# First small pass of the experts: when the leftover rows' gate and up products are computed, with the raw weight release and the scalar engine's wait that go with it

A Trainium2 kernel in raw Bass, reviewed for correctness before it was run.

## The reference

~~~python
import math
import jax, jax.numpy as jnp
from jax import lax
import numpy as np
D_MODEL = 1024
BATCH = 1
SEQ = 512
DEPTH = 2
CHUNK = 64
Q_BLOCK = 128
EPS = 1e-6
ROPE_THETA = 10000.0
CONV_DIM = D_MODEL
CONV_W = 3
SSD_HEADS = 16
SSD_HEAD_DIM = 64
SSD_DIM = SSD_HEADS * SSD_HEAD_DIM
SSD_GROUPS = 2
SSD_STATE = 64
SSD_CONV_W = 4
SSD_CONV_DIM = SSD_DIM + 2 * SSD_GROUPS * SSD_STATE
IN_EVEN = 3 * CONV_DIM + SSD_DIM + SSD_CONV_DIM + SSD_HEADS
MIX_EVEN = CONV_DIM + SSD_DIM
DIFF_HEADS = 8
DIFF_HEAD_DIM = 64
D_FF = 2816
N_EXPERTS = 8
TOP_K = 2
MOE_BLOCK = 128
N_EVEN = (DEPTH + 1) // 2
N_ODD = DEPTH // 2
kernel_name = "hybrid_conv_ssd_diffattn_moe_trunk"
def rmsnorm(x, g):
    xf = x.astype(jnp.float32)
    xf = xf * lax.rsqrt(jnp.mean(xf * xf, axis=-1, keepdims=True) + EPS)
    return (xf * g.astype(jnp.float32)).astype(x.dtype)
def causal_dwconv(x, w):
    k, c = w.shape
    return lax.conv_general_dilated(
        x, w.astype(x.dtype)[:, None, :], window_strides=(1,), padding=[(k - 1, 0)],
        dimension_numbers=("NWC", "WIO", "NWC"), feature_group_count=c)
def swiglu(x, w_gate, w_up, w_down):
    return (jax.nn.silu(x @ w_gate) * (x @ w_up)) @ w_down
def ssd_scan(x, dt, a, bm, cm):
    b, s, g, r, p = x.shape
    n = bm.shape[-1]
    nc = s // CHUNK
    x = x.reshape(b, nc, CHUNK, g, r, p)
    dt = dt.reshape(b, nc, CHUNK, g, r)
    bm = bm.reshape(b, nc, CHUNK, g, n)
    cm = cm.reshape(b, nc, CHUNK, g, n)
    xdt = x * dt[..., None]
    a_cs = jnp.cumsum(jnp.moveaxis(dt * a, 2, -1), axis=-1)
    idx = jnp.arange(CHUNK)
    tri = idx[:, None] >= idx[None, :]
    seg = a_cs[..., :, None] - a_cs[..., None, :]
    decay = jnp.exp(jnp.where(tri, seg, -jnp.inf))
    cb = jnp.einsum("bclgn,bcsgn->bcgls", cm, bm)
    y_diag = jnp.einsum("bcgrls,bcsgrp->bclgrp", cb[:, :, :, None] * decay, xdt)
    decay_states = jnp.exp(a_cs[..., -1:] - a_cs)
    xw = xdt * jnp.moveaxis(decay_states, -1, 2)[..., None]
    states = jnp.einsum("bclgn,bclgrp->bcgrpn", bm, xw)
    chunk_decay = jnp.exp(a_cs[..., -1])
    def step(h, inp):
        st, dec = inp
        return h * dec[..., None, None] + st, h
    h0 = jnp.zeros((b, g, r, p, n), x.dtype)
    _, prev = lax.scan(step, h0, (jnp.moveaxis(states, 1, 0), jnp.moveaxis(chunk_decay, 1, 0)))
    prev = jnp.moveaxis(prev, 0, 1)
    y_off = jnp.einsum("bclgn,bcgrpn->bclgrp", cm, prev) * jnp.moveaxis(jnp.exp(a_cs), -1, 2)[..., None]
    return (y_diag + y_off).reshape(b, s, g, r, p)
def conv_ssd_mixer(h, w_in, conv_w, ssd_conv_w, ssd_conv_b, dt_bias, a_log, d_skip, ssd_norm_g, w_out):
    b, s, _ = h.shape
    proj = h @ w_in
    cuts = np.cumsum([CONV_DIM, CONV_DIM, CONV_DIM, SSD_DIM, SSD_CONV_DIM]).tolist()
    bg, cg, hv, z, xbc, dt_raw = jnp.split(proj, cuts, axis=-1)
    y_a = bg * causal_dwconv(cg * hv, conv_w)
    xbc = jax.nn.silu(causal_dwconv(xbc, ssd_conv_w) + ssd_conv_b.astype(xbc.dtype))
    xs, bm, cm = jnp.split(xbc, [SSD_DIM, SSD_DIM + SSD_GROUPS * SSD_STATE], axis=-1)
    r = SSD_HEADS // SSD_GROUPS
    f32 = jnp.float32
    dt = jax.nn.softplus(dt_raw.astype(f32) + dt_bias.astype(f32))
    a = -jnp.exp(a_log.astype(f32))
    xs5 = xs.astype(f32).reshape(b, s, SSD_GROUPS, r, SSD_HEAD_DIM)
    y = ssd_scan(xs5, dt.reshape(b, s, SSD_GROUPS, r), a.reshape(SSD_GROUPS, r),
                 bm.astype(f32).reshape(b, s, SSD_GROUPS, SSD_STATE),
                 cm.astype(f32).reshape(b, s, SSD_GROUPS, SSD_STATE))
    y = y + d_skip.astype(f32).reshape(SSD_GROUPS, r)[:, :, None] * xs5
    y = y.reshape(b, s, SSD_DIM) * jax.nn.silu(z.astype(f32))
    yg = y.reshape(b, s, SSD_GROUPS, SSD_DIM // SSD_GROUPS)
    yg = yg * lax.rsqrt(jnp.mean(yg * yg, axis=-1, keepdims=True) + EPS)
    y_b = (yg.reshape(b, s, SSD_DIM) * ssd_norm_g.astype(f32)).astype(h.dtype)
    return jnp.concatenate([y_a, y_b], axis=-1) @ w_out
def rope_tables(seq):
    inv = 1.0 / (ROPE_THETA ** (jnp.arange(0, DIFF_HEAD_DIM, 2, dtype=jnp.float32) / DIFF_HEAD_DIM))
    ang = jnp.arange(seq, dtype=jnp.float32)[:, None] * inv[None, :]
    return jnp.cos(ang), jnp.sin(ang)
def apply_rope(x, cos, sin):
    xf = x.astype(jnp.float32)
    half = xf.shape[-1] // 2
    x1, x2 = xf[..., :half], xf[..., half:]
    c, s_ = cos[None, :, None, :], sin[None, :, None, :]
    return jnp.concatenate([x1 * c - x2 * s_, x2 * c + x1 * s_], axis=-1).astype(x.dtype)
def diff_attention(h, w_qkv, q_norm, k_norm, lam_q1, lam_k1, lam_q2, lam_k2, sub_norm, w_o, lambda_init, cos, sin):
    b, s, _ = h.shape
    q, k, v = jnp.split(h @ w_qkv, 3, axis=-1)
    q = apply_rope(rmsnorm(q.reshape(b, s, 2 * DIFF_HEADS, DIFF_HEAD_DIM), q_norm), cos, sin)
    k = apply_rope(rmsnorm(k.reshape(b, s, 2 * DIFF_HEADS, DIFF_HEAD_DIM), k_norm), cos, sin)
    v = v.reshape(b, s, DIFF_HEADS, 2 * DIFF_HEAD_DIM)
    q = jnp.transpose(q, (0, 2, 1, 3))
    k = jnp.transpose(k, (0, 2, 1, 3))
    v = jnp.transpose(v, (0, 2, 1, 3))
    f32 = jnp.float32
    lam = (jnp.exp(jnp.sum(lam_q1.astype(f32) * lam_k1.astype(f32)))
           - jnp.exp(jnp.sum(lam_q2.astype(f32) * lam_k2.astype(f32))) + lambda_init)
    scale = 1.0 / math.sqrt(DIFF_HEAD_DIM)
    outs = []
    for q0 in range(0, s, Q_BLOCK):
        q1 = q0 + Q_BLOCK
        qb, kb, vb = q[:, :, q0:q1], k[:, :, :q1], v[:, :, :q1]
        sc = jnp.einsum("bhqd,bhkd->bhqk", qb, kb).astype(f32) * scale
        qpos = jnp.arange(q0, q1)
        kpos = jnp.arange(q1)
        mask = (kpos[None, :] // CHUNK) <= (qpos[:, None] // CHUNK)
        p = jax.nn.softmax(jnp.where(mask, sc, -jnp.inf), axis=-1)
        p = p.reshape(b, DIFF_HEADS, 2, Q_BLOCK, q1)
        a = p[:, :, 0] - lam * p[:, :, 1]
        outs.append(jnp.einsum("bhqk,bhkd->bhqd", a.astype(v.dtype), vb))
    o = jnp.concatenate(outs, axis=2)
    o = rmsnorm(o, sub_norm) * (1.0 - lambda_init)
    o = jnp.transpose(o, (0, 2, 1, 3)).reshape(b, s, DIFF_HEADS * 2 * DIFF_HEAD_DIM)
    return o @ w_o
def moe_swiglu(h, w_router, w_gate_e, w_up_e, w_down_e):
    b, s, d = h.shape
    t = b * s
    xf = h.reshape(t, d)
    logits = (xf @ w_router).astype(jnp.float32)
    top_logit, top_idx = lax.top_k(logits, TOP_K)
    gates = jax.nn.softmax(top_logit, axis=-1)
    flat_e = top_idx.reshape(-1)
    flat_tok = jnp.repeat(jnp.arange(t, dtype=jnp.int32), TOP_K)
    flat_g = gates.reshape(-1)
    order = jnp.argsort(flat_e)
    se, st, sg = flat_e[order], flat_tok[order], flat_g[order]
    counts = jnp.bincount(flat_e, length=N_EXPERTS)
    starts = jnp.cumsum(counts) - counts
    padded = (counts + MOE_BLOCK - 1) // MOE_BLOCK * MOE_BLOCK
    pends = jnp.cumsum(padded)
    pstarts = pends - padded
    n_assign = t * TOP_K
    dest = pstarts[se] + (jnp.arange(n_assign) - starts[se])
    cap = n_assign + N_EXPERTS * MOE_BLOCK
    n_blocks = cap // MOE_BLOCK
    slot_tok = jnp.full((cap,), t, jnp.int32).at[dest].set(st)
    slot_gate = jnp.zeros((cap,), jnp.float32).at[dest].set(sg)
    block_e = jnp.minimum(jnp.searchsorted(pends, jnp.arange(n_blocks) * MOE_BLOCK, side="right"), N_EXPERTS - 1)
    xpad = jnp.concatenate([xf, jnp.zeros((1, d), xf.dtype)], axis=0)
    xb = xpad[slot_tok].reshape(n_blocks, MOE_BLOCK, d)
    def expert_block(args):
        xblk, e = args
        return swiglu(xblk, w_gate_e[e], w_up_e[e], w_down_e[e])
    yb = lax.map(expert_block, (xb, block_e)).reshape(cap, d)
    out = jnp.zeros((t + 1, d), jnp.float32).at[slot_tok].add(yb.astype(jnp.float32) * slot_gate[:, None])
    return out[:t].astype(h.dtype).reshape(b, s, d)
def setup_inputs(seed: int = 0) -> dict:
    key = jax.random.key(seed)
    ks = iter(jax.random.split(key, 48))
    f32 = jnp.float32
    def normal(shape, scale):
        return jax.random.normal(next(ks), shape, f32) * scale
    def gain(shape):
        return 1.0 + normal(shape, 0.02)
    D, F, E = D_MODEL, D_FF, N_EXPERTS
    dt0 = jnp.exp(jax.random.uniform(next(ks), (N_EVEN, SSD_HEADS), f32) * (math.log(0.1) - math.log(0.001)) + math.log(0.001))
    inp = {
        "x": normal((BATCH, SEQ, D), 1.0),
        "even_norm_mix": gain((N_EVEN, D)),
        "even_w_in": normal((N_EVEN, D, IN_EVEN), D ** -0.5),
        "even_conv_w": normal((N_EVEN, CONV_W, CONV_DIM), CONV_W ** -0.5),
        "ssd_conv_w": normal((N_EVEN, SSD_CONV_W, SSD_CONV_DIM), SSD_CONV_W ** -0.5),
        "ssd_conv_b": normal((N_EVEN, SSD_CONV_DIM), 0.02),
        "ssd_dt_bias": dt0 + jnp.log(-jnp.expm1(-dt0)),
        "ssd_a_log": jnp.log(jax.random.uniform(next(ks), (N_EVEN, SSD_HEADS), f32, 1.0, 16.0)),
        "ssd_d": gain((N_EVEN, SSD_HEADS)),
        "ssd_norm_g": gain((N_EVEN, SSD_DIM)),
        "even_w_out": normal((N_EVEN, MIX_EVEN, D), MIX_EVEN ** -0.5),
        "even_norm_ffn": gain((N_EVEN, D)),
        "ffn_w_gate": normal((N_EVEN, D, F), D ** -0.5),
        "ffn_w_up": normal((N_EVEN, D, F), D ** -0.5),
        "ffn_w_down": normal((N_EVEN, F, D), F ** -0.5),
        "odd_norm_mix": gain((N_ODD, D)),
        "attn_w_qkv": normal((N_ODD, D, 3 * D), D ** -0.5),
        "attn_q_norm": gain((N_ODD, DIFF_HEAD_DIM)),
        "attn_k_norm": gain((N_ODD, DIFF_HEAD_DIM)),
        "attn_lambda_q1": normal((N_ODD, DIFF_HEAD_DIM), 0.1),
        "attn_lambda_k1": normal((N_ODD, DIFF_HEAD_DIM), 0.1),
        "attn_lambda_q2": normal((N_ODD, DIFF_HEAD_DIM), 0.1),
        "attn_lambda_k2": normal((N_ODD, DIFF_HEAD_DIM), 0.1),
        "attn_sub_norm": gain((N_ODD, 2 * DIFF_HEAD_DIM)),
        "attn_w_o": normal((N_ODD, D, D), D ** -0.5),
        "odd_norm_ffn": gain((N_ODD, D)),
        "moe_w_router": normal((N_ODD, D, E), D ** -0.5),
        "moe_w_gate": normal((N_ODD, E, D, F), D ** -0.5),
        "moe_w_up": normal((N_ODD, E, D, F), D ** -0.5),
        "moe_w_down": normal((N_ODD, E, F, D), F ** -0.5),
    }
    return inp
def reference(x, even_norm_mix, even_w_in, even_conv_w, ssd_conv_w, ssd_conv_b, ssd_dt_bias, ssd_a_log,
              ssd_d, ssd_norm_g, even_w_out, even_norm_ffn, ffn_w_gate, ffn_w_up, ffn_w_down,
              odd_norm_mix, attn_w_qkv, attn_q_norm, attn_k_norm, attn_lambda_q1, attn_lambda_k1,
              attn_lambda_q2, attn_lambda_k2, attn_sub_norm, attn_w_o, odd_norm_ffn,
              moe_w_router, moe_w_gate, moe_w_up, moe_w_down):
    cos, sin = rope_tables(x.shape[1])
    for layer in range(DEPTH):
        i = layer // 2
        if layer % 2 == 0:
            h = rmsnorm(x, even_norm_mix[i])
            x = x + conv_ssd_mixer(h, even_w_in[i], even_conv_w[i], ssd_conv_w[i], ssd_conv_b[i],
                                   ssd_dt_bias[i], ssd_a_log[i], ssd_d[i], ssd_norm_g[i], even_w_out[i])
            h = rmsnorm(x, even_norm_ffn[i])
            x = x + swiglu(h, ffn_w_gate[i], ffn_w_up[i], ffn_w_down[i])
        else:
            lambda_init = 0.8 - 0.6 * math.exp(-0.3 * layer)
            h = rmsnorm(x, odd_norm_mix[i])
            x = x + diff_attention(h, attn_w_qkv[i], attn_q_norm[i], attn_k_norm[i], attn_lambda_q1[i],
                                   attn_lambda_k1[i], attn_lambda_q2[i], attn_lambda_k2[i], attn_sub_norm[i],
                                   attn_w_o[i], lambda_init, cos, sin)
            h = rmsnorm(x, odd_norm_ffn[i])
            x = x + moe_swiglu(h, moe_w_router[i], moe_w_gate[i], moe_w_up[i], moe_w_down[i])
    return x
_drawn_inputs = setup_inputs
def setup_inputs(seed=0):
    import zlib
    import numpy as np
    out = dict(_drawn_inputs(seed))
    spreads = {}
    factors = {'ssd_norm_g': 2.799,
     'even_norm_ffn': 2.736,
     'attn_q_norm': 3.157,
     'attn_k_norm': 4.298,
     'attn_lambda_q1': 3.038,
     'attn_lambda_k1': 3.929,
     'attn_lambda_k2': 3.842,
     'attn_sub_norm': 21.672,
     'odd_norm_ffn': 8.0}
    for name, (base, spread) in spreads.items():
        noise = np.random.default_rng([zlib.crc32(name.encode()), seed]).standard_normal(out[name].shape)
        drawn = base * np.exp(spread * noise) if base else spread * noise
        out[name] = __import__('jax').numpy.asarray(drawn.astype(out[name].dtype))
    for name, factor in factors.items():
        out[name] = (out[name] * factor).astype(out[name].dtype)
    return out
~~~

## The kernel before

This version passed the check below.

Parts that the change does not touch are left out, as marked.

~~~python
import math
import numpy as np
import concourse.bass as bass
from concourse import mybir
F32 = mybir.dt.float32
F32R = mybir.dt.float32r
BF16 = mybir.dt.bfloat16
I32 = mybir.dt.int32
U32 = mybir.dt.uint32
ALU = mybir.AluOpType
ACT = mybir.ActivationFunctionType
AX = mybir.AxisListType
P = 128
D = 1024
SEQ = 512
NT = SEQ // P
KD = D // P
EPS = 1e-6
LINE = 1024
INFO = 8
ROW = D + INFO
NO_TOKEN = 1024.0
SSD_HEADS, SSD_HD, SSD_N = 16, 64, 64
GROUP_HEADS = SSD_HEADS // 2
XBC_TILES = (D + 4 * SSD_N) // P
COL_CG, COL_HV, COL_Z, COL_XBC = D, 2 * D, 3 * D, 4 * D
COL_END = 4 * D + XBC_TILES * P + SSD_HEADS
HEADS, HD = 16, 64
PAIRS = HEADS // 2
SCALE = 1.0 / math.sqrt(HD)
LAMBDA_INIT = 0.8 - 0.6 * math.exp(-0.3)
MASKED = 1e30
FF = 2816
FT = FF // P
HALF_FT = FT // 2
HALF_UNITS = (HALF_FT + 1) // 2
E = 8
GROUP = 32
CAP = 160
FREE = 132
SMALL = 4
WIDE = E - SMALL
RESTS = WIDE + 1
RANK_WIDTHS = (CAP,) + (FREE,) * WIDE + (P,) * (SMALL - 1)
EXTRA = 7
MAXPASS = E + EXTRA
ROUNDS = FT // 2
WSLOTS = 4
S_CHUNKS = 6
S_RAW = 8
S_HL = 6
S_AHEAD = 5
S_UNITS = 3 * (FT // 4 * 4 + FT % 4)
S_LOADS = S_UNITS // 2
RAW_SLOTS = 4
HL_SLOTS = 4
AHEAD = 3
UNIT = KD * P
U_XBC = 0
U_DT = U_XBC + XBC_TILES
U_Z = U_DT + 1
U_A = U_Z + 8
U_OUT = U_A + 3 * KD
U_FF = U_OUT + 16
FF_HALF = 2 * HALF_FT + 2 * HALF_UNITS
U_QKV = U_FF + 2 * FF_HALF
U_WO = U_QKV + 24
N_UNITS = U_WO + 8
G_Z, G_OUT, G_DOWN, G_QKV, G_WO = 0, 2, (4, 5), 8, 15
HID_BANK = (4, 0)
TURN_BANK = (4, 4, 0, 4, 0)
FIRST_BANK = (0, 0, 4)
R_CONV, R_SCONV, R_SBIAS = 0, 3 * KD, 3 * KD + 4 * XBC_TILES
R_GAIN = R_SBIAS + XBC_TILES
R_FIRST = R_GAIN + KD
N_COLS = R_FIRST + KD
def build_trunk(nc, t, h_slots):
# ... lines 78 to 153 left out
    ps = nc.alloc_psum_tensor("ps", [P, 8, 512], F32)
# ... lines 155 to 159 left out
    def sem(name):
        sems[name] = nc.alloc_semaphore(name)
# ... lines 162 to 199 left out
    N = len(items)
    VALUE_STEP = 3
    O_STEP = 22
    TURN_O, SCORE = 1, 4
# ... lines 204 to 1601 left out
def build_experts(nc, out, h_slots, acc_evac, soft_end, x_sb, sem, place, ps, gain, gain_in, ident, ones, t_incl, stat,
# ... lines 1603 to 1622 left out
    pass_info, o2 = place("pass_info", [P, 4, 2], F32, o2)
    rest_info, o2 = place("rest_info", [P, 4, 2], F32, o2)
    out_rows = out[0]
    last_rows, _ = place("last_rows", [P, D], F32, scratch + 65536 - D * 4)
    last_sums, _ = place("last_sums", [P, D], F32, 5 * NT * D * 4 + 2 * D * 4)
    place_no, o3 = place("place_no", [P, CAP], F32, scratch + 49152)
    pick, _ = place("pick", [P, NT, CAP], F32, o3)
    w_home = (scratch, scratch + 24576, NT * D * 4 + 24576, NT * D * 4)
    s_home = [w_home[i // 3] + 8192 * (i % 3) for i in range(6)] + [0, 8192]
    s_raw = [place(f"s_raw{i}", [P, 2, 1024], F32, s_home[i])[0] for i in range(S_RAW)]
    s_hi = [place(f"s_hi{i}", [P, 1024], F32R, w_home[2 + i // 3] + 8192 * (i % 3))[0] for i in range(S_HL)]
    s_lo = [place(f"s_lo{i}", [P, 1024], F32R, w_home[2 + i // 3] + 8192 * (i % 3) + 4096)[0] for i in range(S_HL)]
    s_silu, o_s = place("s_silu", [P, 2, 512], F32, 4 * NT * D * 4)
    s_hid, o_s = place("s_hid", [P, 2, 512], F32, o_s)
    xT_rest, o_s = place("xT_rest", [P, KD, CAP2], F32, o_s)
    assert o_s <= 4 * NT * D * 4 + 2 * KD * CAP * 4
    s_hid_hi, o_s = place("s_hid_hi", [P, 2, 512], F32R, o_hid)
    s_hid_lo, o_s = place("s_hid_lo", [P, 2, 512], F32R, o_s)
    s_x1_hi, o_s = place("s_x1_hi", [P, KD, P], F32R, o_s)
    rest_silu, o_s = place("rest_silu", [P, 2, P], F32, o_s)
    rest_hid, o_s = place("rest_hid", [P, P], F32, o_s)
    rest_hidT, o_s = place("rest_hidT", [P, 2, P], F32, o_s)
    assert o_s <= o_hid + (FT + 2) * CAP * 4
    s_x1_lo, _ = place("s_x1_lo", [P, KD, P], F32R, scratch + 65536 - D * 4)
    s_x0_hi, o_s = place("s_x0_hi", [P, KD, P], F32R, 8 * NT * D * 4)
    s_x0_lo, _ = place("s_x0_lo", [P, KD, P], F32R, o_s)
    s_x_hi, s_x_lo = (s_x0_hi, s_x1_hi), (s_x0_lo, s_x1_lo)
    def cut(lo, n):
        return rt[:, lo:lo + n]
    table_spare, logits, tops = cut(8, 4), cut(16, 32), cut(48, 32)
    chosen, onehot = cut(80, 8), cut(96, 64)
    sel, rank, cnt = cut(160, 32), cut(192, 32), cut(224, 8)
    more, end, first_more = cut(232, 8), cut(240, 8), cut(248, 8)
    slot_f, gate, iota_e, iota_w, ones8 = cut(256, 8), cut(264, 8), cut(272, 8), cut(280, 16), cut(296, 8)
    key, sorted_key = cut(304, 8), cut(312, 8)
    work, gdiff = cut(320, 64), cut(384, 12)
    pass_e, pos = cut(400, 8), cut(416, 8)
    width_e, base_e, delta_e, over = cut(424, 8), cut(432, 8), cut(440, 8), cut(600, 32)
    steps, first_e, back_no = cut(448, 128), cut(88, 8), cut(632, 8)
    swap, keep, top_g, mine = cut(576, 4), cut(580, 4), cut(584, 8), cut(592, 4)
    slot_i, extra_i = idx[:, 0:8], idx[:, 16:17]
    token_f, part_no, extra_no, lower = cut(396, 4), cut(596, 1), cut(597, 1), cut(598, 1)
    gate_diff, gate_exp, sel_made, ranked = sem("gate_diff"), sem("gate_exp"), sem("sel_made"), sem("ranked")
    routing, scattered = sem("routing"), sem("scattered")
    ORDER_MADE, PICK_MADE, EXTRAS_MADE, SLOTS_MADE = 1, 2, 3, 4
    rows_got, pool_step = sem("rows_got"), sem("pool_step")
    x_turned, x_copied, xT_made = sem("x_turned"), sem("x_copied"), sem("xT_made")
    tile_done, silu_done, hid_made = sem("tile_done"), sem("silu_done"), sem("hid_made")
    down_done, acc_read = sem("down_done"), sem("acc_read")
    y_turned, y_copied = sem("y_turned"), sem("y_copied")
    first_in, info_got = sem("first_in"), sem("info_got")
    out_begun, sums_got, sums_made, sums_stored = sem("out_begun"), sem("sums_got"), sem("sums_made"), sem("sums_stored")
    places_ready, picked = sem("places_ready"), sem("picked")
    xT_started = sem("xT_started")
    s_in = [sem(f"s_in{i}") for i in range(S_RAW)]
    s_high, s_low, s_used = sem("s_high"), sem("s_low"), sem("s_used")
    s_x_high, s_x_low = sem("s_x_high"), sem("s_x_low")
    s_silu_done, s_hid_made, s_hid_turned = sem("s_silu_done"), sem("s_hid_made"), sem("s_hid_turned")
    s_hid_high, s_hid_low = sem("s_hid_high"), sem("s_hid_low")
    s_y_copied, last_got, last_made = sem("s_y_copied"), sem("last_got"), sem("last_made")
    LAST_PIECES = ((0, 0, 512), (1, 0, 256), (1, 256, 256))
    def rows_through(w):
        return 32 * min(w, RESTS) + 16 * max(0, w - RESTS)
    def infos_through(w):
        return 2 * min(w, RESTS) + max(0, w - RESTS)
    def sums_through(w):
        return 2 * min(w, RESTS) + max(0, min(w, E - 1) - RESTS)
    def small_x_turned(t):
        return 2 * WIDE + 1 + t + min(t, 1)
    def main_uses(s):
        return (WIDE * ROUNDS - s + WSLOTS - 1) // WSLOTS
    def extra_uses(s):
        return (ROUNDS - s + WSLOTS - 1) // WSLOTS
    def chunk_units(r):
        return 4 if r < S_CHUNKS - 1 else FT % 4
    def gate_unit(t, r):
        return t * S_UNITS + sum(2 * chunk_units(q) + (chunk_units(q - 1) if q else 0) for q in range(r))
    def up_unit(t, r):
        return gate_unit(t, r) + chunk_units(r)
    def down_unit(t, r):
        return up_unit(t, r + 1) + chunk_units(r + 1) if r + 1 < S_CHUNKS else (t + 1) * S_UNITS - chunk_units(r)
    def chunk_end(u):
        ends = [f(0, r) + chunk_units(r) for r in range(S_CHUNKS) for f in (gate_unit, up_unit, down_unit)]
        return min(e for e in ends if e > u)
    def chunk_banks(t, r):
        return (4, 5) if t == 0 or r % 2 == 0 or (t, r) == (1, 1) else (2, 3)
    def turned_bank(t, r):
        return 6 if t == 0 else 6 + r % 2
    def same_banks(t, r):
        return (t == 0 and r > 0) or (t == 1 and r <= 2)
    def wait_low(eng, u):
        eng.wait_ge(s_low, u + 1)
    def low_part(eng, u):
        eng.wait_ge(s_high, u + 1)
        return eng.tensor_tensor(s_lo[u % S_HL][:], s_raw[u // 2 % S_RAW][:, u % 2, :], s_hi[u % S_HL][:].bitcast(F32),
                                 ALU.subtract)
    def n_extra(eng):
        return eng.value_load(extra_i[0:1, :], min_val=0, max_val=EXTRA)
    @block.sync
    def _(sp):
        def load_rows(w):
            sp.dma_start(x_rows[:], h_slots[bass.ds(w * CAP, P), :]).then_inc(rows_got, 16)
            sp.dma_start(x_rows2[0:CAP2, :], h_slots[bass.ds(w * CAP + P, CAP2), :]).then_inc(rows_got, 16)
        def load_small_rows(w):
            sp.dma_start(x_rows[:], h_slots[w * CAP:w * CAP + P, :]).then_inc(rows_got, 16)
        def load_small(t):
            w = WIDE + t
            e = sp.value_load(pass_t[0:1, 0, w:w + 1], min_val=0, max_val=E - 1)
            w_gate, w_up, w_down = t_moe
            def load(u, src, n):
                q = u // 2
                if q in (0, 3):
                    sp.wait_ge(down_done, WIDE * ROUNDS - 3 + q // 3)
                if q == 6:
                    sp.wait_ge(out_begun, 16 * NT)
                if q >= S_RAW and 2 * (q - S_RAW) < S_UNITS:
                    sp.wait_ge(s_used, chunk_end(2 * (q - S_RAW)))
                elif q >= S_RAW:
                    wait_low(sp, 2 * (q - S_RAW) + 1)
                sp.dma_start(s_raw[q % S_RAW][:].rearrange("p a (b n) -> p (a b) n", n=n),
                             src.rearrange("(k p) n -> p k n", p=P)).then_inc(s_in[q % S_RAW], 16)
            for r in range(S_CHUNKS):
                c = slice(512 * r, min(512 * r + 512, FT * P))
                for u0, weight in ((gate_unit(t, r), w_gate), (up_unit(t, r), w_up)):
                    if r < S_CHUNKS - 1:
                        load(u0, weight[e, 0:D // 2, c], 512)
                        load(u0 + 2, weight[e, D // 2:D, c], 512)
                    else:
                        load(u0, weight[e, :, c], 256)
                for q in ((r - 1,) if 1 <= r < S_CHUNKS - 1 else (r - 1, r) if r else ()):
                    for i in range(0, chunk_units(q), 2):
                        b = 4 * q + i
                        load(down_unit(t, q) + i, w_down[e, b * P:(b + 2) * P, :], D)
                if r == 0 and t + 1 < SMALL:
                    sp.wait_ge(x_turned, small_x_turned(t))
                    sp.wait_ge(info_got, infos_through(w + 1))
                    load_small_rows(w + 1)
        sp.wait_ge(routing, ORDER_MADE)
        for w in range(WIDE):
            e = sp.value_load(pass_t[0:1, 0, w:w + 1], min_val=0, max_val=E - 1)
            for r in range(ROUNDS):
                u = w * ROUNDS + r
                if u >= WSLOTS:
                    sp.wait_ge(down_done, u - WSLOTS + 1)
                load_expert_round(sp, e, r, u % WSLOTS)
                if r == (WSLOTS if w else WSLOTS + 2):
                    if w == 0:
                        sp.wait_ge(scattered, 16 * 2 * NT)
                        sp.dma_start(first_info[:, 0, :], h_slots[0:P, D:ROW]).then_inc(first_in, 16)
                        sp.dma_start(first_info[0:CAP2, 1, :], h_slots[P:CAP, D:ROW]).then_inc(first_in, 16)
                    else:
                        sp.wait_ge(info_got, infos_through(w + 1))
                    sp.wait_ge(x_turned, w * 2 + 2)
                    load_rows(w + 1)
                if w == 1 and r < NT:
                    if r == 0:
                        sp.wait_ge(acc_evac, 48)
                    sp.dma_start(out_rows[r * P:(r + 1) * P, :], x_sb[:, r, :]).then_inc(out_begun, 16)
        for t in range(SMALL):
            load_small(t)
        sp.wait_ge(routing, EXTRAS_MADE)
        n = n_extra(sp)
        with sp.Fori(0, EXTRA) as x:
            with sp.If(x < n):
                e = sp.value_load(pass_t[0:1, 0, bass.ds(x + E, 1)], min_val=0, max_val=E - 1)
                sp.wait_ge(x_turned, x * 2 + (2 * RESTS + SMALL - 1))
                sp.wait_ge(info_got, x * 2 + infos_through(E))
                load_rows(x + E)
                sp.wait_ge(s_used, SMALL * S_UNITS)
                for r in range(ROUNDS):
                    sp.wait_ge(down_done, x * ROUNDS + (WIDE * ROUNDS + max(0, r - WSLOTS + 1)))
# ... lines 1794 to 1797 left out
    def _(pe):
# ... lines 1799 to 1846 left out
                    mm = pe.matmul(ps[:, d // 3, (d % 3) * CAP:(d % 3) * CAP + width],
                                   w_slots[s][2][:, f % 2, d * P:(d + 1) * P], hid[:, f, 0:width],
                                   start=(f == 0 and d % 3 == 0), stop=(f == FT - 1), skip_group_check=True)
            mm.then_inc(down_done, 1)
        def main_pass(w, width):
            def hidden(f):
                u, g = w * ROUNDS + f // 2, w * FT + f
                s = u % WSLOTS
                if f % 2 == 0:
                    pe.wait_ge(gate_in[s], 16 * (u // WSLOTS + 1))
                    pe.wait_ge(up_in[s], 16 * (u // WSLOTS + 1))
                if g >= 3:
                    pe.wait_ge(hid_made, g - 2)
                hidden_tile(f, 3 + g % 3, s, width, g == 0)
            def down_round(r):
                u = w * ROUNDS + r
                pe.wait_ge(hid_made, w * FT + 2 * r + 2)
                pe.wait_ge(down_in[u % WSLOTS], 16 * (u // WSLOTS + 1))
                down(r, u % WSLOTS, width)
            if w:
                pe.wait_ge(xT_made, w + 1)
            else:
                pe.wait_ge(xT_started, 2)
            for r in range(ROUNDS):
                if r == 8:
                    if w + 1 < WIDE:
                        pe.wait_ge(x_copied, w * 2 + 3)
                    else:
                        pe.wait_ge(s_x_low, 2)
                hidden(2 * r)
                hidden(2 * r + 1)
                if r == 1 and w >= 1:
                    pe.wait_ge(acc_read, w)
                    pe.wait_ge(x_copied, w * 2 + 2)
                    turn_y(0, P)
                if r == 2 and w >= 1:
                    pe.wait_ge(y_copied, w * 2 - 1)
                    turn_y(P, CAP2)
                if r == 6:
                    if w >= 1:
                        pe.wait_ge(y_copied, w * 2)
                    pe.wait_ge(rows_got, 32 * (w + 1))
                    turn_x_main()
                if r == 8:
                    turn_x_rest()
                if r >= 1:
                    down_round(r - 1)
            down_round(ROUNDS - 1)
        def small_pass(t):
            xh, xl = s_x_hi[t % 2], s_x_lo[t % 2]
            def products(out, sh, sl, u, cut, first, last):
                wh, wl = s_hi[u % S_HL][:, cut], s_lo[u % S_HL][:, cut]
                pe.matmul(out, sh, wh, start=first, stop=False, skip_group_check=True)
                pe.matmul(out, sh, wl, start=False, stop=False, skip_group_check=True)
                return pe.matmul(out, sl, wh, start=False, stop=last, skip_group_check=True)
            def rest_hidden(u0, r, half):
                n = 512 if r < S_CHUNKS - 1 else 256
                for i in range(chunk_units(r)):
                    for j in range(1024 // n):
                        k = 1024 // n * i + j
                        for c in range(n // P):
                            mm = pe.matmul(ps[GROUP * c:GROUP * c + GROUP, (3, 7)[half], 0:P], xT_rest[:, k, :],
                                           s_raw[(u0 + i) // 2 % S_RAW][:, i % 2, n * j + P * c:n * j + P * c + P],
                                           start=(k == 0), stop=(k == KD - 1), skip_group_check=True)
                return mm
            def rest_down(u0, r):
                for f in range(chunk_units(r)):
                    for c in range(4):
                        mm = pe.matmul(ps[GROUP * c:GROUP * c + GROUP, 2, 0:256],
                                       rest_hidT[:, r % 2, GROUP * f:GROUP * f + GROUP],
                                       s_raw[(u0 + f) // 2 % S_RAW][:, f % 2, 256 * c:256 * c + 256],
                                       start=(r == 0 and f == 0), stop=(4 * r + f == FT - 1), skip_group_check=True)
                return mm
            def hidden_cols(u0, r, bank, half, then=None):
                n = 512 if r < S_CHUNKS - 1 else 256
                per = 1024 // n
                for i in range(chunk_units(r)):
                    wait_low(pe, u0 + i)
                    for j in range(per):
                        k = per * i + j
                        mm = products(ps[:, bank, 0:n], xh[:, k, :], xl[:, k, :], u0 + i, slice(n * j, n * j + n),
                                      k == 0, k == KD - 1)
                    if t == 0 and i == chunk_units(r) - 1:
                        mm = rest_hidden(u0, r, half)
                    mm.then_inc(s_used, 1)
                    if then and i == (chunk_units(r) - 1 if t == 0 else min(2, chunk_units(r) - 1)):
                        then()
            def turn_hidden(r):
                g = t * S_CHUNKS + r
                pe.wait_ge(s_hid_made, g + 1)
                if g >= 2:
                    pe.wait_ge(s_hid_low, g - 1)
                if r == 2 or r == 3:
                    pe.wait_ge(s_x_low, 2 * min(t + 2, SMALL))
                if t == 0:
                    m = GROUP * chunk_units(r)
                    pe.transpose(ps[:, 3, 2 * P:2 * P + m], rest_hid[0:m, :], ident[0:m, 0:m])
                for b in range(chunk_units(r)):
                    mm = pe.transpose(ps[:, turned_bank(t, r), b * P:(b + 1) * P], s_hid[:, r % 2, b * P:(b + 1) * P], ident[:])
                mm.then_inc(s_hid_turned, 1)
            def down_rows(r, then=None):
                g = t * S_CHUNKS + r
                pe.wait_ge(s_hid_low, g + 1)
                u0 = down_unit(t, r)
                if t == SMALL - 1 and r == S_CHUNKS - 1:
                    wait_low(pe, u0 + 1)
                    for h in range(2):
                        for i in range(2):
                            c = slice(i * P, (i + 1) * P)
                            mm = products(ps[:, h, :], s_hid_hi[:, r % 2, c], s_hid_lo[:, r % 2, c], u0 + i,
                                          slice(512 * h, 512 * h + 512), False, i == 1)
                        mm.then_inc(s_used, 1)
                    return
                for i in range(chunk_units(r)):
                    wait_low(pe, u0 + i)
                    c = slice(i * P, (i + 1) * P)
                    for h in range(2):
                        mm = products(ps[:, h, :], s_hid_hi[:, r % 2, c], s_hid_lo[:, r % 2, c], u0 + i,
                                      slice(512 * h, 512 * h + 512), r == 0 and i == 0, 4 * r + i == FT - 1)
                    if t == 0 and i == chunk_units(r) - 1:
                        mm = rest_down(u0, r)
                    mm.then_inc(s_used, 1)
                    if then and i == 1:
                        then()
            pe.wait_ge(s_x_low, 2 * t + 2)
            if t == 0:
                pe.wait_ge(x_copied, 2 * WIDE + 1)
            for r in range(S_CHUNKS):
                g = t * S_CHUNKS + r
                gate_bank, up_bank = chunk_banks(t, r)
                if same_banks(t, r):
                    pe.wait_ge(s_silu_done, g)
                elif g >= 2:
                    pe.wait_ge(s_silu_done, g - 1)
                if t == 1 and r == 3:
                    pe.wait_ge(y_copied, 2 * WIDE + 1)
                hidden_cols(gate_unit(t, r), r, gate_bank, 0, (lambda: turn_hidden(r - 1)) if r else None)
                if t == 0 and r == 1:
                    pe.wait_ge(y_copied, 2 * WIDE - 1)
                    turn_y(P, CAP2, 0)
                if same_banks(t, r):
                    pe.wait_ge(s_hid_made, g)
                elif g >= 2:
                    pe.wait_ge(s_hid_made, g - 1)
                hidden_cols(up_unit(t, r), r, up_bank, 1)
                if t == 0 and r == 0:
                    pe.wait_ge(acc_read, WIDE)
                    turn_y(0, P, 0)
                if t == 0 and r == 1:
                    pe.wait_ge(y_copied, 2 * WIDE)
                if r == 2 and 0 < t < SMALL - 1:
                    pe.wait_ge(rows_got, 32 * WIDE + 16 * (t + 1))
                    pe.wait_ge(s_hid_low, g)
                    turn_x_main()
                if r == 1:
                    if t >= 1:
                        pe.wait_ge(s_y_copied, 2 * t)
                if r >= 1:
                    down_rows(r - 1, (lambda: turn_hidden(r)) if r == S_CHUNKS - 1 else None)
                if t == 0 and r == 2:
                    pe.wait_ge(rows_got, 32 * WIDE + 16)
                    pe.wait_ge(s_hid_made, 3)
                    turn_x_main()
            down_rows(S_CHUNKS - 1)
        for w in range(WIDE):
            main_pass(w, FREE)
# ... lines 2013 to 2020 left out
            pe.wait_ge(xT_made, x + (WIDE + 1))
            for r in range(ROUNDS):
                s = r % WSLOTS
                there = x * (16 * extra_uses(s)) + 16 * (main_uses(s) + r // WSLOTS + 1)
                pe.wait_ge(gate_in[s], there)
                pe.wait_ge(up_in[s], there)
                for f in (2 * r, 2 * r + 1):
                    if f >= 3:
                        pe.wait_ge(hid_made, x * FT + (WIDE * FT + f - 2))
                    hidden_tile(f, 3 + f % 3, s, CAP)
                pe.wait_ge(hid_made, x * FT + (WIDE * FT + 2 * r + 2))
                pe.wait_ge(down_in[s], there)
                down(r, s, CAP)
            pe.wait_ge(acc_read, x + (WIDE + 1))
            turn_y(0, P)
            turn_y(P, CAP2, 3)
        pe.wait_ge(routing, EXTRAS_MADE)
        n = n_extra(pe)
        with pe.Fori(0, EXTRA) as x:
            with pe.If(x < n):
                extra_pass(x)
    @block.scalar
    def _(act):
        act.wait_ge(gate_diff, 1)
        act.activation(gdiff[:, 4:8], gdiff[:, 0:4], ACT.Exp).then_inc(gate_exp, 1)
        act.activation(table_spare, gdiff[:, 0:4], ACT.Silu)
        for b in range(2):
            act.wait_ge(picked, b + 1)
            act.activation(xT[:, 3 * b:3 * b + 3, :], ps[:, b, 0:3 * CAP].rearrange("p (a b) -> p a b", a=3),
                           ACT.Copy).then_inc(xT_started, 1)
        def gate_act(f, bank):
            act.activation(silu_g[:, f % 2, :], ps[:, bank, 0:CAP], ACT.Silu).then_inc(silu_done, 1)
        def copy_y(dst, rows, gates, bank=6):
            for h in range(2):
                ins = act.activation(dst[0:rows, 512 * h:512 * h + 512], ps[0:rows, bank + h, :], ACT.Copy,
                                     scale=gates[0:rows, :])
            ins.then_inc(y_copied, 1)
        def copy_wide_main(w, bank=6):
            act.wait_ge(y_turned, 2 * w + 1)
            act.wait_ge(info_got, infos_through(w + 1))
            if w >= 1:
                act.wait_ge(sums_made, 2 * w - 1)
            copy_y(y_rows, P, pass_info[:, w % 3, 1:2], bank)
        def copy_wide_rest(w, bank=6):
            act.wait_ge(y_turned, 2 * w + 2)
            if w >= 1:
                act.wait_ge(sums_made, 2 * w)
            copy_y(y_rows2, CAP2, rest_info[:, w % 3, 1:2], bank)
        def small_x_high(t):
            act.wait_ge(x_turned, small_x_turned(t))
            for h in range(2):
                act.activation(s_x_hi[t % 2][:, 4 * h:4 * h + 4, :], ps[:, 6 + h, :].rearrange("p (a b) -> p a b", a=4),
                               ACT.Copy).then_inc(s_x_high, 1)
        made = [0]
        def high_parts(upto):
            while made[0] <= min(upto, SMALL * S_UNITS - 1):
                u = made[0]
                q = u // 2
                act.wait_ge(s_in[q % S_RAW], 16 * (q // S_RAW + 1))
                if u in (0, 3):
                    act.wait_ge(down_done, WIDE * ROUNDS - 1 + u // 3)
                if u >= S_HL:
                    act.wait_ge(s_used, u - S_HL + 1)
                act.activation(s_hi[u % S_HL][:], s_raw[q % S_RAW][:, u % 2, :], ACT.Copy).then_inc(s_high, 1)
                made[0] += 1
        def small_pass(t):
            def hidden_high(r):
                g = t * S_CHUNKS + r
                n = chunk_units(r) * P
                act.wait_ge(s_hid_turned, g + 1)
                if t == 0:
                    m = GROUP * chunk_units(r)
                    act.activation(rest_hidT[:, r % 2, 0:m], ps[:, 3, 2 * P:2 * P + m], ACT.Copy)
                act.activation(s_hid_hi[:, r % 2, 0:n], ps[:, turned_bank(t, r), 0:n], ACT.Copy).then_inc(s_hid_high, 1)
            for r in range(S_CHUNKS):
                g = t * S_CHUNKS + r
                n = 512 if r < S_CHUNKS - 1 else 256
                high_parts(up_unit(t, r) - 1 + S_AHEAD)
                if r == 0 and t >= 1:
                    small_y_copy(t - 1, y_rows)
                if r >= 1:
                    hidden_high(r - 1)
                act.wait_ge(s_used, up_unit(t, r))
                if g >= 2:
                    act.wait_ge(s_hid_made, g - 1)
                if t == 0:
                    m = GROUP * chunk_units(r)
                    act.activation(rest_silu[0:m, r % 2, :], ps[0:m, 3, 0:P], ACT.Silu)
                act.activation(s_silu[:, r % 2, 0:n], ps[:, chunk_banks(t, r)[0], 0:n], ACT.Silu).then_inc(s_silu_done, 1)
                if t == 0 and r == 1:
                    copy_wide_rest(WIDE - 1, 0)
                high_parts(up_unit(t, r) + chunk_units(r) - 1 + S_AHEAD)
                if t == 1 and r == 1:
                    rest_y_copy()
                if t == 0 and r == 0:
                    copy_wide_main(WIDE - 1, 0)
                if r == 2 and 0 < t < SMALL - 1:
                    small_x_high(t + 1)
                if r == S_CHUNKS - 1:
                    high_parts(down_unit(t, r - 1) + S_AHEAD)
                    hidden_high(r)
                if r >= 1:
                    high_parts(down_unit(t, r - 1) + chunk_units(r - 1) - 1 + S_AHEAD)
                if t == 0 and r == 2:
                    small_x_high(1)
        def rest_y_copy():
            act.wait_ge(info_got, infos_through(RESTS))
            act.wait_ge(sums_made, 2 * WIDE)
            for c in range(4):
                ins = act.activation(y_rows2[0:GROUP, 256 * c:256 * c + 256], ps[GROUP * c:GROUP * c + GROUP, 2, 0:256],
                                     ACT.Copy)
            ins.then_inc(y_copied, 1)
            act.wait_ge(y_copied, 2 * WIDE + 1)
            act.activation(y_rows2[0:CAP2, :], y_rows2[0:CAP2, :], ACT.Copy, scale=rest_info[0:CAP2, WIDE % 3, 1:2]
                           ).then_inc(y_copied, 1)
        def small_y_copy(t, dst):
            w = WIDE + t
            act.wait_ge(s_used, (t + 1) * S_UNITS)
            act.wait_ge(info_got, infos_through(w + 1))
            act.wait_ge(sums_made, sums_through(w))
            for h in range(2):
                act.activation(dst[:, 512 * h:512 * h + 512], ps[:, h, :], ACT.Copy,
                               scale=pass_info[:, w % 3, 1:2]).then_inc(s_y_copied, 1)
        def last_y_copy():
            act.wait_ge(info_got, infos_through(E))
            for h, c, n in LAST_PIECES:
                act.wait_ge(s_used, SMALL * S_UNITS - 1 + h)
                act.activation(last_rows[:, 512 * h + c:512 * h + c + n], ps[:, h, c:c + n], ACT.Copy,
                               scale=pass_info[:, (E - 1) % 3, 1:2]).then_inc(s_y_copied, 1)
        for w in range(WIDE):
            for f in range(FT):
                g = w * FT + f
                act.wait_ge(tile_done, g + 1)
                if g >= 2:
                    act.wait_ge(hid_made, g - 1)
                gate_act(f, 3 + g % 3)
                if f == 4 and w >= 1:
                    copy_wide_main(w - 1)
                if f == 6 and w >= 1:
                    copy_wide_rest(w - 1)
                if f == 14 and w + 1 == WIDE:
                    small_x_high(0)
        for t in range(SMALL):
            small_pass(t)
        last_y_copy()
        act.wait_ge(routing, EXTRAS_MADE)
        n = n_extra(act)
        with act.Fori(0, EXTRA) as x:
            with act.If(x < n):
                for f in range(FT):
                    act.wait_ge(tile_done, x * FT + (WIDE * FT + f + 1))
                    act.wait_ge(hid_made, x * FT + (WIDE * FT + f - 1))
                    gate_act(f, 3 + f % 3)
                act.wait_ge(y_turned, x * 2 + (2 * WIDE + 1))
                act.wait_ge(info_got, x * 2 + (infos_through(E) + 2))
                act.wait_ge(sums_made, x * 2 + sums_through(E))
                copy_y(y_rows, P, pass_info[:, 3, 1:2])
                act.wait_ge(y_turned, x * 2 + (2 * WIDE + 2))
                copy_y(y_rows2, CAP2, rest_info[:, 3, 1:2], 3)
    @block.gpsimd
    def _(pool):
        pool.iota(place_no[:], [[1, CAP]], base=1, channel_multiplier=0, allow_small_or_imprecise_dtypes=True)
        pool.drain().then_inc(places_ready, 1)
        pool.wait_ge(routing, SLOTS_MADE)
        pool.wait_ge(tile_done, 5)
# ... lines 2186 to 2247 left out
    def _(dve):
# ... lines 2249 to 2419 left out
        def small_pass(t):
            def hidden_low(r):
                g = t * S_CHUNKS + r
                n = chunk_units(r) * P
                dve.wait_ge(s_hid_high, g + 1)
                dve.tensor_tensor(s_hid_lo[:, r % 2, 0:n], ps[:, turned_bank(t, r), 0:n], s_hid_hi[:, r % 2, 0:n].bitcast(F32),
                                  ALU.subtract).then_inc(s_hid_low, 1)
            for r in range(S_CHUNKS):
                g = t * S_CHUNKS + r
                n = 512 if r < S_CHUNKS - 1 else 256
                if t == 0 and r == 0:
                    low_parts(2)
                    dve.wait_ge(down_done, WIDE * ROUNDS)
                    copy_acc()
                low_parts(up_unit(t, r) - 1 + S_AHEAD)
                if r >= 1:
                    hidden_low(r - 1)
                low_parts(up_unit(t, r) + chunk_units(r) - 1 + S_AHEAD)
                dve.wait_ge(s_used, up_unit(t, r) + chunk_units(r))
                dve.wait_ge(s_silu_done, g + 1)
                if g >= 2:
                    dve.wait_ge(s_hid_turned, g - 1)
                if t == 0:
                    m = GROUP * chunk_units(r)
                    dve.tensor_tensor(rest_hid[0:m, :], ps[0:m, 7, 0:P], rest_silu[0:m, r % 2, :], ALU.mult)
                dve.tensor_tensor(s_hid[:, r % 2, 0:n], ps[:, chunk_banks(t, r)[1], 0:n], s_silu[:, r % 2, 0:n], ALU.mult
                                  ).then_inc(s_hid_made, 1)
                if r == 2 and 0 < t < SMALL - 1:
                    small_x_low(t + 1)
                    main_info(WIDE + t + 1)
                if r == S_CHUNKS - 1:
                    low_parts(down_unit(t, r - 1) + S_AHEAD)
                    hidden_low(r)
                if r >= 1:
                    low_parts(down_unit(t, r - 1) + chunk_units(r - 1) - 1 + S_AHEAD)
                if t == 0 and r == 2:
                    small_x_low(1)
# ... lines 2457 to 2516 left out
INPUTS = ["x", "even_norm_mix", "even_w_in", "even_conv_w", "ssd_conv_w", "ssd_conv_b", "ssd_dt_bias", "ssd_a_log",
# ... lines 2518 to 2521 left out
def build(nc, t, out):
    h_slots = nc.dram_tensor("h_slots", (MAXPASS * CAP, ROW), F32, kind="Internal").ap()
# ... lines 2524 to 2532 left out
def kernel(**inputs):
# ... lines 2534 to 2537 left out
    for name in INPUTS:
        a = np.ascontiguousarray(inputs[name])
        arrays[f"in_{name}"] = a
        t[name] = nc.dram_tensor(f"in_{name}", a.shape, mybir.dt.from_np(a.dtype), kind="ExternalInput").ap()
# ... lines 2542 to 2544 left out
    for name in ("x_features", "columns"):
        t[name] = nc.dram_tensor(f"in_{name}", arrays[f"in_{name}"].shape, F32, kind="ExternalInput").ap()
    t["rope"] = nc.dram_tensor("in_rope", (SEQ, 2, HD // 2), F32, kind="ExternalInput").ap()
    out = nc.dram_tensor("out_x", (1, SEQ, D), F32, kind="ExternalOutput").ap()
# ... lines 2549 to 2551 left out
~~~

## The change

In the first small pass (`t == 0`) the leftover rows of its expert share the streamed weights with that expert's first 128 rows. The change computes their gate and up products together at the end of the up chunk, so these plain F32 products interrupt the split-precision stream once per chunk instead of twice. Raw gate weights must therefore live until the up chunk ends, so `chunk_end` no longer counts gate ends. The scalar engine prepares its high parts first and then waits for the up chunk before it applies Silu.

~~~diff
--- before.py
+++ after.py
@@ -1701,9 +1701,9 @@
         return gate_unit(t, r) + chunk_units(r)
     def down_unit(t, r):
         return up_unit(t, r + 1) + chunk_units(r + 1) if r + 1 < S_CHUNKS else (t + 1) * S_UNITS - chunk_units(r)
     def chunk_end(u):
-        ends = [f(0, r) + chunk_units(r) for r in range(S_CHUNKS) for f in (gate_unit, up_unit, down_unit)]
+        ends = [f(0, r) + chunk_units(r) for r in range(S_CHUNKS) for f in (up_unit, down_unit)]
         return min(e for e in ends if e > u)
     def chunk_banks(t, r):
         return (4, 5) if t == 0 or r % 2 == 0 or (t, r) == (1, 1) else (2, 3)
     def turned_bank(t, r):
@@ -1925,10 +1925,11 @@
                     for j in range(per):
                         k = per * i + j
                         mm = products(ps[:, bank, 0:n], xh[:, k, :], xl[:, k, :], u0 + i, slice(n * j, n * j + n),
                                       k == 0, k == KD - 1)
-                    if t == 0 and i == chunk_units(r) - 1:
-                        mm = rest_hidden(u0, r, half)
+                    if t == 0 and half == 1 and i == chunk_units(r) - 1:
+                        rest_hidden(gate_unit(t, r), r, 0)
+                        mm = rest_hidden(u0, r, 1)
                     mm.then_inc(s_used, 1)
                     if then and i == (chunk_units(r) - 1 if t == 0 else min(2, chunk_units(r) - 1)):
                         then()
             def turn_hidden(r):
@@ -2099,9 +2100,13 @@
                 if r == 0 and t >= 1:
                     small_y_copy(t - 1, y_rows)
                 if r >= 1:
                     hidden_high(r - 1)
-                act.wait_ge(s_used, up_unit(t, r))
+                if t == 0:
+                    high_parts(up_unit(t, r) + chunk_units(r) - 1 + S_AHEAD)
+                    act.wait_ge(s_used, up_unit(t, r) + chunk_units(r))
+                else:
+                    act.wait_ge(s_used, up_unit(t, r))
                 if g >= 2:
                     act.wait_ge(s_hid_made, g - 1)
                 if t == 0:
                     m = GROUP * chunk_units(r)
~~~

## The check

The check is the build for the chip, then a run in the instruction-level simulator with its race detector on. The run must end, and the outputs must be finite and agree with the reference within bounds. The ways it can end:

A. it passes
B. a data race: two accesses to the same memory (SBUF, PSUM or DRAM) that nothing orders, a PSUM bank conflict among them
C. a semaphore race: a wait that different increments can meet, or an increment or clear that is not ordered with a wait and can change what the wait sees
D. deadlock or hang: instructions wait on each other for ever, whether the build finds the cycle, the simulator stops, or the run times out
E. NaN or inf turns up in an output or on the way
F. wrong values: finite, but they differ from the reference by more than the check allows
G. a read of memory that was never written or still holds another tile's data, or an access out of bounds
H. the build refuses the kernel: no space, an operand or instruction that the hardware rules do not allow, or a check of the builder such as low-precision accumulation
I. the chip stops the program with an error

## The review, before the run

**Raw weights.** For `t == 0` the units are G0 0-3, U0 4-7, G1 8-11, U1 12-15, D0 16-19, G2 20-23, U2 24-27, and so on. `chunk_end` now draws on up ends 8, 16, 28, 40, 52, 60 and down ends 20, 32, 44, 56, 64, 66.
- Load q=8 overwrites units 0-1 and waits for 8. Load q=12 overwrites units 8-9 and waits for 16. Load q=18 overwrites units 20-21 and waits for 28.
- The last up increment sits on `mm = rest_hidden(u0, r, 1)`, after both leftover products. The gate weights are therefore still present when they are read. Safe.

**Deadlock.** The later releases do not form a cycle.
- U2 (q=12, 13) waits for 16, which needs only units through 15. q=24 waits for 40, q=30 for 52 and q=36 for 60; each needs only earlier loads.
- The new `high_parts(up_unit(t, r) + chunk_units(r) - 1 + S_AHEAD)` ends at unit up+8 for a full chunk. That needs `s_used >= up+3`, which the PE reaches with low parts already made through up+4.
- At r=1 the PE waits for `y_copied` 7. That comes from `copy_wide_main` in the scalar engine's r=0 trip, before the new wait for 16. `y_copied` 8 is awaited only after the up chunk. Closed.

**Banks 4, 5 and 7.** The next gate chunk waits for `s_silu_done >= g`, and the next up chunk waits for `s_hid_made >= g`. `turn_x_main` at r=2 waits for `s_hid_made` 3. Safe.

**Silu inputs.** Silu now waits for `s_used` to reach the up end, so it reads finished leftover gate sums. `rest_silu` and `s_silu` still alternate on `r % 2`, guarded by `s_hid_made >= g-1`. Safe.

**Bank 3, the least trusted place.** It holds two things: leftover gate sums in columns 0:128, and the transpose of `rest_hid` in columns 256 onward.
- Before, the gate sums of trip r were written at the end of the gate chunk, behind `s_silu_done >= g`. `turn_hidden(r - 1)` then wrote the transpose. Nothing on the PE touched bank 3 during the up chunk, while ACT read it in `hidden_high(r - 1)`.
- Now the order on the PE is gate chunk, `turn_hidden(r - 1)`, up chunk, then `rest_hidden(gate_unit(t, r), r, 0)` into bank 3. ACT's read `act.activation(rest_hidT[...], ps[:, 3, 2 * P:2 * P + m], ACT.Copy)` waits for `s_hid_turned`, but the PE does not wait for that read.

At r=1, between the transpose and the new gate matmuls, the PE waits for these:
- `y_copied` 7, from ACT's r=0 trip.
- `s_hid_made` 1, from DVE's r=0 trip.
- `wait_low` for units 12 to 15, so `s_low` up to 16.

ACT makes high parts through unit 16 with `high_parts(up_unit(t, r) - 1 + S_AHEAD)` before `hidden_high(0)`. DVE makes low parts through unit 16 before `hidden_low(0)`. None of the three waits implies that ACT has read bank 3.

The first PE waits that do are `y_copied` 8 and then `s_hid_low >= g + 1` in `down_rows(0)`, both after the whole up chunk. The same gap repeats for r=2 to 5.

The bytes differ, but the bank and the quadrants are the same. The Trainium skill's PSUM page counts a TensorE write beside a ScalarE read there as a collision, even on disjoint columns. ACT will usually be early, because the up products take a while, but timing is not an order. A wait on `s_hid_high >= g` before the leftover gate products would close it.

**Numerics.** The products, groups and start flags are unchanged. A start clears written bits in bank 3, not the transposed data. No new uninitialised read or shape appears.

Chances: A 0.16, B 0.73, C 0.02, D 0.04, E 0.01, F 0.02, G 0.01, H 0.01, I 0.00.

Forecast: B.

## The result

The version failed with a data race.

~~~text
PsumBankConflict: PSUM bank conflict (core 0): PE WRITE(ps) and the earlier Activation READ(ps) both use PSUM bank 3, partitions 0-31, and nothing orders them: the earlier instruction is Activation instruction #669 and engine PE is only synchronized with Activation instructions through #667. Two engines may not access one 2048-byte PSUM bank within the same 32-partition quadrant at the same time, reads included and whether or not their bytes overlap (here partitions 0-127 on Activation and 0-31 on PE): the bank is one single-ported RAM per partition and the hardware does not arbitrate. On trn2 the NEFF runs to completion and NRT reports TRAINIUM_NC_ERROR_TYPE_PSUM_COLLISION (NRT_EXEC_COMPLETED_WITH_ERR, code 1004), a colliding read can return corrupted data and a colliding Activation or DVE write is mostly dropped; measured for every pairing of a PE write, an Activation read or write and a DVE read or write in one block, clean across quadrants and across banks. Order the two with a semaphore wait, or put them on different banks. (neuron-cc's scheduler fences such pairs, in a pass concourse does not run; Tile serializes the accesses to each PSUM bank.)
Prior Instruction I-16690 : ACT Activation wait:S[s_hid_turned]>=1 out=[dt.float32@rest_hidT_8982_set:[[256, 128], [1, 128]]] in=[dt.float32@ps_set+1792:[[4096, 128], [1, 128]], 0, 1, 0] func=ActivationFunctionType.Copy 
Current Instruction I-13167 :  PE Matmult out=[dt.float32@ps_set+1536:[[4096, 32], [1, 128]]] in=[dt.float32@s_raw4_8958_set:[[2048, 128], [1, 128]], dt.float32@xT_rest_8976_set:[[256, 128], [1, 32]]] start_tensor_calc=True stop_tensor_calc=False tile_size=(128, 32) tile_position=(0, 0) 
~~~

## The repair

A later version passed the same check. Against the failing version:

~~~diff
--- before.py
+++ after.py
@@ -1921,18 +1921,20 @@
                 n = 512 if r < S_CHUNKS - 1 else 256
                 per = 1024 // n
                 for i in range(chunk_units(r)):
                     wait_low(pe, u0 + i)
                     for j in range(per):
                         k = per * i + j
                         mm = products(ps[:, bank, 0:n], xh[:, k, :], xl[:, k, :], u0 + i, slice(n * j, n * j + n),
                                       k == 0, k == KD - 1)
                     if t == 0 and half == 1 and i == chunk_units(r) - 1:
+                        if r:
+                            pe.wait_ge(s_hid_high, r)
                         rest_hidden(gate_unit(t, r), r, 0)
                         mm = rest_hidden(u0, r, 1)
                     mm.then_inc(s_used, 1)
                     if then and i == (chunk_units(r) - 1 if t == 0 else min(2, chunk_units(r) - 1)):
                         then()
             def turn_hidden(r):
                 g = t * S_CHUNKS + r
                 pe.wait_ge(s_hid_made, g + 1)
                 if g >= 2:
~~~

## Why

**The fault.** In the changed `hidden_cols`, the leftover gate products moved from the gate chunk to the end of the up chunk: `rest_hidden(gate_unit(t, r), r, 0)`. They write PSUM bank 3, columns 0:128. `turn_hidden` uses the same bank for the transpose of `rest_hid`, at `ps[:, 3, 2 * P:2 * P + m]`. The scalar engine reads that transpose in `hidden_high`.

**Order on PE at t=0, r=1, before the change.**
- The gate chunk waits for `s_silu_done`.
- The gate sums go into bank 3.
- `turn_hidden(0)` puts the transpose into bank 3.
- The up chunk does not touch bank 3.
- `down_rows(0)` waits for `s_hid_low >= 1`, which follows the ACT read. Only after that does a later gate chunk write bank 3 again.

**After the change.** The transpose comes first. The gate sums are then written at the end of the up chunk, still ahead of `down_rows(0)`. The ACT read now falls between two PE writes of one bank, and only its start is ordered, by `s_hid_turned`.

**The message fits this trip.**
- `ps_set+1792` is 3·512+256, the transpose columns, and the ACT instruction waits for `s_hid_turned` at 1. That is `hidden_high(0)`, which ACT calls in trip r=1.
- `ps_set+1536` is bank 3, column 0. The moving operand is `s_raw4`; `gate_unit(0, 1)` is 8, and 8//2 % 8 is 4. With `start_tensor_calc=True` on partitions 0-31, this is the first leftover gate matmul of r=1 (k=0, c=0).

**Why no wait covers it.** Between the transpose and this matmul, the printed PE code has waits of three kinds.
- `y_copied` at 7 comes from `copy_wide_main` in ACT's r=0 trip.
- `s_hid_made` at 1 comes from DVE's r=0 trip.
- `wait_low` for units 12 to 15 asks for `s_low` up to 16.

In its r=1 trip ACT first makes the high parts of units 13 to 16 and only then calls `hidden_high(0)`. The low part of unit 15 therefore vouches for the high part of unit 15 and for nothing later. The message agrees: PE knows ACT through #667, and the read is #669. Taking #667 and #668 as the high parts of units 15 and 16 fits those numbers, though the listing does not name them.

The column ranges are disjoint, but the bank and the quadrant are shared, and the checker counts that as a conflict.

**The repair.** Its added lines are `if r:` and `pe.wait_ge(s_hid_high, r)`, placed before both leftover products.
- In `hidden_high(r - 1)` the read of bank 3 comes first. The second activation, into `s_hid_hi`, carries `.then_inc(s_hid_high, 1)`.
- There is one increment per call of `hidden_high`, and the calls come in order, so for t=0 the value r means that `hidden_high(r - 1)` has run on the in-order ACT queue.
- Trip 0 has no earlier transpose, hence `if r`.

The wait cannot close a cycle. ACT needs `s_hid_turned >= r`, which PE has raised during the gate chunk. It also needs high parts only through unit up+4, which wait for `s_used >= up-1`, and the finished gate chunk has already passed that count. The `s_used` counts that release the raw loads of those units are lower still.

This is a real order, not a silenced check: the bank stays shared, and the write now follows the read. The repair has no other lines. The `chunk_end` edit and the later Silu wait of the failing version stay as they were, and the repaired version passed with them. So neither of them was the fault.

**Not settled.** The simulator stopped at the first conflict. By the code, trips r=2 to 5 had the same gap, but no run shows them failing. How much the added wait costs in time is not shown.

## On a chip

It can do harm: the Trainium skill's PSUM page reports, as measured, that a TensorE write and a ScalarE read overlapping on one bank and quadrant raise `PSUM_COLLISION` (status 1004) and mostly give the reader wrong data, even on disjoint columns. Here that would damage `rest_hidT`. Whether the two overlap in time in this kernel is not shown; the up products stand between the transpose and the write and may give ACT a head start.

## The review in hindsight

The review named the fault and the right letter. The step that decided it was listing bank 3's two tenants and replaying the new PE order, "gate chunk, `turn_hidden(r - 1)`, up chunk, then `rest_hidden(gate_unit(t, r), r, 0)` into bank 3". It then asked of each PE wait in between whether it implies the ACT read.

It counted `s_low` to 16 against ACT making high parts through unit 16 before `hidden_high(0)`. That matches the message's gap from #667 to #669. It also refused to take the long up chunk as an order, and did not let the disjoint columns close the question.

The wait it proposed, `s_hid_high >= g`, is the wait the repair adds, since g equals r when t is 0. Its statement that trips 2 to 5 have the same gap follows from the code, but only r=1 was reported by the run.

## What to carry to other kernels

When work moves later on one engine, list every tenant of the PSUM bank it writes. For each access of that bank by another engine that must come first, find the wait that now puts it before the write; the wait that used to do so may stand after the new place. Disjoint columns do not help, because bank and 32-partition quadrant are what count. A wait on a neighbouring stream orders only what the other engine issued up to that increment, so count whether the read comes before or after it in that engine's program.
